# Hybrid SSM and attention block with a mixture-of-experts feed-forward

A Trainium2 kernel in raw Bass, and a series of changes to it. Each change is traced through the code, then its result is given.

The kernel runs one block on 256 tokens of width 1024: an input projection, a state-space branch with a GLU, an attention branch, their merged output projection, and a routed feed-forward over 32 experts. SP streams weight pieces through four `stream` slots and the experts' weights through `ring`, PE multiplies and transposes into eight PSUM banks, ACT and DVE evacuate and transform, and Pool builds constants and tables. The experts run as software-pipelined blocks of 64 token slots; `block_work` of block `i` also gathers block `i + 1` and combines block `i - 1`, and extra blocks run at the end for experts with more than 64 tokens. Every order between engines is made by hand with counting semaphores, which the loops wait for at values computed from the block index.

## The inputs

The reference program's inputs, by name, type and shape:

~~~text
x: float32 [1, 256, 1024]
norm1_gain: float32 [1, 1024]
w_in: float32 [1, 1024, 5632]
lambda_re: float32 [1, 32, 64]
lambda_im: float32 [1, 32, 64]
log_dt: float32 [1, 32]
ssm_b_re: float32 [1, 32, 64, 16]
ssm_b_im: float32 [1, 32, 64, 16]
ssm_c_re: float32 [1, 32, 16, 64]
ssm_c_im: float32 [1, 32, 16, 64]
ssm_d: float32 [1, 32, 16]
w_glu: float32 [1, 512, 512]
b_glu: float32 [1, 512]
q_norm_gain: float32 [1, 64]
k_norm_gain: float32 [1, 64]
lambda_q1: float32 [1, 64]
lambda_k1: float32 [1, 64]
lambda_q2: float32 [1, 64]
lambda_k2: float32 [1, 64]
subln_gain: float32 [1, 128]
w_proj_ssm: float32 [1, 512, 1024]
w_proj_attn: float32 [1, 1024, 1024]
w_out: float32 [1, 1024, 1024]
norm2_gain: float32 [1, 1024]
w_router: float32 [1, 1024, 32]
b_router: float32 [1, 32]
w_exp1: float32 [1, 32, 1024, 2048]
b_exp1: float32 [1, 32, 2048]
w_exp2: float32 [1, 32, 1024, 1024]
b_exp2: float32 [1, 32, 1024]
~~~

## The kernel

This version passes the check below. Parts that the changes do not touch are left out, as marked.

~~~python
import math
from contextlib import ExitStack
import concourse.bass as bass
from concourse import mybir
ALU = mybir.AluOpType
ACT = mybir.ActivationFunctionType
AX = mybir.AxisListType
F32 = mybir.dt.float32
I32 = mybir.dt.int32
P = 128
D = 1024
S = 256
TT = S // P
KT = D // P
SW = 512
CT = SW // P
NST = 16
HEADS = 8
E = 32
FF = 1024
SLOT = 64
N = 512
EPS = 1e-5
LAMBDA_INIT = 0.8 - 0.6 * math.exp(-0.3 * 0)
SCALE = 0.125
MASKED = -1e30
MAGIC = 1.5 * 2.0 ** 23
# ... lines 28 to 33 left out
MAX_EXTRA = 16
W1P, W2P = 8, 4
LRE, LIM, LDT, G1, BG, DS, SG, QG, KG, G2 = 0, 32, 64, 96, 104, 108, 112, 113, 114, 115
P_GLU, P_PSSM, P_PATT, P_WOUT, N_PIECES = 22, 23, 25, 29, 33
SSM_AT = {4: [0], 5: [1], 6: [2], 7: [3], 8: [4], 9: [5], 10: [6, 7], 11: [8, 9], 12: [10, 11, 12], 13: [13, 14, 15]}
def hybrid_block(nc, t, out):
    x_d, w_in_d = t["x"], t["w_in"]
    ctx = ExitStack()
    with ctx:
        def sb(name, shape, dt=F32):
            return ctx.enter_context(nc.sbuf_tensor(name, shape, dt))
        def sem(name):
            return ctx.enter_context(nc.semaphore(name))
        bank01 = ctx.enter_context(nc.psum_tensor("bank01", [P, 2, N], F32))
        bank23 = ctx.enter_context(nc.psum_tensor("bank23", [P, 2, N], F32))
        bank = [bank01[:, 0, :], bank01[:, 1, :], bank23[:, 0, :], bank23[:, 1, :]]
        t_bank = ctx.enter_context(nc.psum_tensor("t_bank", [P, N], F32))
        y_bank = ctx.enter_context(nc.psum_tensor("y_bank", [P, N], F32))
        pair = ctx.enter_context(nc.psum_tensor("pair", [P, 2, N], F32))
# ... lines 53 to 154 left out
        turn_base = sem("turn_base")
        piece_used = sem("piece_used")
        chunk_read = sem("chunk_read")
        qk_sq = sem("qk_sq")
# ... lines 159 to 183 left out
        z_ready = sem("z_ready")
        glu_ps = sem("glu_ps")
        glu_sig = sem("glu_sig")
        sout_ready = sem("sout_ready")
        gates_sig = sem("gates_sig")
        merged_s = sem("merged_s")
        mT_ps = sem("mT_ps")
        mT_ready = sem("mT_ready")
        x1_ready = sem("x1_ready")
        x1_std = sem("x1_std")
        x1_sq = sem("x1_sq")
        h2_ready = sem("h2_ready")
        h2T_ps = sem("h2T_ps")
        h2T_ready = sem("h2T_ready")
        logit_ps = sem("logit_ps")
        top_ready = sem("top_ready")
        gexp = sem("gexp")
        picked = sem("picked")
        rank_ps = sem("rank_ps")
        gates_ready = sem("gates_ready")
        gT_ps = sem("gT_ps")
        gT_ready = sem("gT_ready")
        bias2_ps = sem("bias2_ps")
        acc_ready = sem("acc_ready")
        table_ready = sem("table_ready")
        w1_used = sem("w1_used")
        w2_used = sem("w2_used")
        sel_ready = sem("sel_ready")
        selg_ready = sem("selg_ready")
        xg_ps = sem("xg_ps")
        xT_ready = sem("xT_ready")
        hid_ps = sem("hid_ps")
        g_ready = sem("g_ready")
        hid_read = sem("hid_read")
        um_ready = sem("um_ready")
        sig_ready = sem("sig_ready")
        act_ready = sem("act_ready")
        actT_ps = sem("actT_ps")
        actT_ready = sem("actT_ready")
        put_ps = sem("put_ps")
        put_ready = sem("put_ready")
        y_ready = sem("y_ready")
        comb_ps = sem("comb_ps")
        added = sem("added")
        ps_xg, ps_act, ps_y, ps_put = bank[2], bank[3], t_bank, y_bank
        def col(a, n=1):
            return stat[:, a:a + n]
# ... lines 231 to 243 left out
        def stream_source(i):
            def cut(w, kh, n):
                return w[512 * kh:512 * kh + 512, N * n:N * n + N].rearrange("(k p) n -> p k n", p=P)
            if i < P_GLU:
                return cut(w_in_d[0], i % 2, i // 2)
            if i == P_GLU:
                return cut(t["w_glu"][0], 0, 0)
            if i < P_PATT:
                return cut(t["w_proj_ssm"][0], 0, i - P_PSSM)
            if i < P_WOUT:
                return cut(t["w_proj_attn"][0], (i - P_PATT) % 2, (i - P_PATT) // 2)
            return cut(t["w_out"][0], (i - P_WOUT) % 2, (i - P_WOUT) // 2)
        def w1_source(e, k):
            return t["w_exp1"][0, bass.ds(e, 1), P * k:P * k + P, :].rearrange("e p n -> p (e n)")
        def w2_source(e, m):
            return t["w_exp2"][0, bass.ds(e, 1), 2 * P * m:2 * P * m + 2 * P, :].rearrange("e (k p) n -> p (e k) n", p=P)
        def ring_w2(m):
            return ring[:, W1P + m, :].rearrange("p (k n) -> p k n", k=2)
        @block.sync
        def _(sp):
            sp.dma_start(x_acc[:, :, :], x_d[0].rearrange("(t p) n -> p t n", p=P)).then_inc(x_in, 16)
            def stream_piece(i):
                if i >= 4:
                    sp.wait_ge(piece_used, i - 3)
                sp.dma_start(stream[:, i % 4, :].rearrange("p (k n) -> p k n", k=4),
                             stream_source(i)).then_inc(piece_in[i % 4], 16)
            for i in range(6):
                stream_piece(i)
            for k in range(2):
                sp.dma_start(ring[:, k, :], w1_source(0, k)).then_inc(w1_in[k], 16)
            for i in range(6, 18):
                stream_piece(i)
            sp.wait_ge(xs_ready, NST)
            for m in range(W2P):
                sp.dma_start(ring_w2(m), w2_source(0, m)).then_inc(w2_in[m], 16)
            sp.dma_start(b2_sb, t["b_exp2"][0]).then_inc(b2_in, 16)
            for i in range(18, P_PATT):
                stream_piece(i)
            sp.wait_ge(oT_ps, 4)
            for k in range(2, W1P):
                sp.dma_start(ring[:, k, :], w1_source(0, k)).then_inc(w1_in[k], 16)
            for i in range(P_PATT, N_PIECES):
                stream_piece(i)
            sp.wait_ge(piece_used, N_PIECES)
            sp.dma_start(b1_row, t["b_exp1"][0, 0:1, :]).then_inc(b1_in, 16)
            def load_block(i, e):
                for k in range(W1P):
                    sp.wait_ge(w1_used, (i - 1) * W1P + k + 1)
                    sp.dma_start(ring[:, k, :], w1_source(e, k)).then_inc(w1_in[k], 16)
                sp.wait_ge(hid_ps, i)
                sp.dma_start(b1_row, t["b_exp1"][0, bass.ds(e, 1), :]).then_inc(b1_in, 16)
                for m in range(W2P):
                    sp.wait_ge(w2_used, (i - 1) * W2P + m + 1)
                    sp.dma_start(ring_w2(m), w2_source(e, m)).then_inc(w2_in[m], 16)
            with sp.Fori(1, E) as e:
                load_block(e, e)
            sp.wait_ge(table_ready, 1)
            extra = sp.value_load(table[0:1, 0:1], min_val=0, max_val=MAX_EXTRA)
            with sp.If(extra > 0):
                with sp.Fori(0, extra) as j:
                    e = sp.value_load(table[0:1, bass.ds(j + 2, 1)], min_val=0, max_val=E - 1)
                    load_block(j + E, e)
            sp.wait_ge(added, (extra + E) * 2)
            sp.dma_start(out[0].rearrange("(t p) n -> p t n", p=P), x_acc[:, :, :]).then_inc(out_in, 16)
            sp.wait_ge(out_in, 16)
        @block.gpsimd
        def _(pool):
            n_step = [0]
            def step(ins):
                n_step[0] += 1
                ins.then_inc(pool_step, 1)
                pool.wait_ge(pool_step, n_step[0])
            nc.gpsimd.memset(prow[:, :], 0.0).then_inc(zeroed, 1)
            nc.gpsimd.memset(att[:, 0:2048], 0.0).then_inc(zeroed, 1)
            step(nc.gpsimd.memset(ones[:, :], 1.0))
            step(nc.gpsimd.memset(ident[:, :], 0.0))
            nc.gpsimd.affine_select(out=ident[:, :], in_=ident[:, :], compare_op=ALU.not_equal, fill=1.0, base=0,
                                    pattern=[[-1, P]], channel_multiplier=1).then_inc(consts, 1)
            nc.gpsimd.affine_select(out=before[:, :], in_=ones[:, :], compare_op=ALU.is_gt, fill=0.0, base=0,
                                    pattern=[[1, P]], channel_multiplier=-1).then_inc(consts, 1)
            step(nc.gpsimd.memset(causal[:, :, :], 0.0))
            for b in (0, 2):
                nc.gpsimd.affine_select(out=causal[:, b, :], in_=causal[:, b, :], compare_op=ALU.is_ge, fill=MASKED,
                                        base=0, pattern=[[-1, P]], channel_multiplier=1).then_inc(consts, 1)
            nc.gpsimd.iota(iota[:, :], pattern=[[1, 5 * SLOT]], base=0, channel_multiplier=0,
                           allow_small_or_imprecise_dtypes=True).then_inc(consts, 1)
            pool.wait_ge(turn_base, 1)
            for half in range(2):
                js = slice(8 * half, 8 * half + 8)
                for n, pr, pi in ((64, "t1", "t2"), (128, "th", "thk")):
                    def wide(name):
                        return sm[name][:, js].unsqueeze(2).to_broadcast([P, 8, n])
# ... lines 336 to 347 left out
        def _(act):
# ... lines 349 to 388 left out
            for r in range(2):
                nc.scalar.copy(bT[:, :, r, :], pair[:, r, :].rearrange("p (c n) -> p c n", c=CT)).then_inc(bT_ready, 1)
            act.wait_ge(sin_in, 1)
            nc.scalar.activation(sm["sh"], sm["thr"], ACT.Sin, scale=0.5).then_inc(sin_ready, 1)
            nc.scalar.activation(sm["ch"], sm["thr"], ACT.Sin, scale=0.5, bias=half_pi).then_inc(sin_ready, 1)
            def copy_t(dst, ps, gain=None, view=None):
                if gain is None:
                    nc.scalar.copy(dst, ps).then_inc(t_read, 1)
                else:
                    nc.scalar.activation(dst, ps, ACT.Identity, scale=gain).then_inc(t_read, 1)
            for c in range(7):
                act.wait_ge(piece_used, 2 * c + 2)
                b = 2 * (c % 2)
                if c == 0:
# ... lines 403 to 426 left out
            for h in range(HEADS):
# ... lines 428 to 434 left out
                if h % 2:
                    c = 7 + h // 2
                    g = h // 2
                    act.wait_ge(piece_used, 2 * c + 2)
                    if h == 1:
                        act.wait_ge(turns_ready, 2)
# ... lines 441 to 443 left out
                act.wait_ge(aT_ps, h + 1)
                nc.scalar.copy(aT, t_bank[:, 0:384].rearrange("p (b n) -> p b n", b=3)).then_inc(aT_ready, 1)
                act.wait_ge(o_ps, h + 1)
                for qt in range(2):
# ... lines 448 to 457 left out
            for ct in range(CT):
                if ct < 2:
                    act.wait_ge(glu_ps, 1)
                else:
                    act.wait_ge(piece_used, P_GLU + 1)
                nc.scalar.activation(glu_g[:, S * ct:S * ct + S], pair[:, ct // 2, S * (ct % 2):S * (ct % 2) + S], ACT.Sigmoid,
                                     bias=pcol[:, BG + ct:BG + ct + 1]).then_inc(glu_sig, 1)
# ... lines 465 to 488 left out
            act.wait_ge(gT_ps, 1)
            nc.scalar.copy(gateT[:, :], t_bank[0:E, 0:S]).then_inc(gT_ready, 1)
            def block_work(i):
                act.wait_ge(g_ready, i + 1)
                nc.scalar.activation(s_act, g_act, ACT.Sigmoid, scale=1.702).then_inc(sig_ready, 1)
                act.wait_ge(actT_ps, i + 1)
                nc.scalar.copy(actT, ps_act[:, :].rearrange("p (j n) -> p j n", j=4)).then_inc(actT_ready, 1)
                act.wait_ge(put_ps, i + 1)
                nc.scalar.copy(put, ps_put[:, 0:S]).then_inc(put_ready, 1)
                act.wait_ge(w2_used, (i + 1) * W2P)
                nc.scalar.copy(y_sb, ps_y[:, :]).then_inc(y_ready, 1)
# ... lines 500 to 508 left out
        def _(dve):
            V = nc.vector
            n_step = [0]
            def mark(ins):
                n_step[0] += 1
                ins.then_inc(dve_step, 1)
            def sync():
                dve.wait_ge(dve_step, n_step[0])
            def step(ins):
                mark(ins)
                sync()
            def mul(out, a, b):
                return V.tensor_tensor(out, a, b, ALU.mult)
# ... lines 522 to 530 left out
            dve.wait_ge(pcol_ps, 1)
            V.tensor_copy(pcol[:, :], t_bank[:, 0:P]).then_inc(pcol_ready, 1)
            dve.wait_ge(pcol_ready, 1)
            step(V.tensor_scalar(sub_gain, pcol[:, SG:SG + 1], 1.0 - LAMBDA_INIT, None, ALU.mult))
# ... lines 535 to 539 left out
            def exponential(x):
                step(V.tensor_scalar(sm[x], sm[x], -100.0, 88.0, ALU.max, ALU.min))
                step(V.tensor_scalar(sm["k"], sm[x], LOG2E, MAGIC, ALU.mult, ALU.add))
                step(V.tensor_scalar(sm["k"], sm["k"], MAGIC, -127.0, ALU.subtract, ALU.max))
                step(V.scalar_tensor_tensor(sm["r"], sm["k"], -LN2_HI, sm[x], ALU.mult, ALU.add))
                step(V.scalar_tensor_tensor(sm["r"], sm["k"], -LN2_LO, sm["r"], ALU.mult, ALU.add))
                mark(V.tensor_scalar(sm["pw"].bitcast(I32), sm["k"], 127.0, 2.0 ** 23, ALU.add, ALU.mult))
                step(V.tensor_scalar(sm["q"], sm["r"], 1.0 / 8, 1.0, ALU.mult, ALU.add))
                for n in (7, 6, 5, 4, 3, 2):
                    step(mul(sm["q"], sm["q"], sm["r"]))
                    step(V.tensor_scalar(sm["q"], sm["q"], 1.0 / n, 1.0, ALU.mult, ALU.add))
                step(mul(sm["q"], sm["q"], sm["r"]))
# ... lines 552 to 600 left out
                def wide(name):
                    return sm[name].unsqueeze(2).to_broadcast([P, NST, n])
# ... lines 603 to 616 left out
            dve.wait_ge(c_ps, 2)
            cre = t_bank[:, :].rearrange("p (j n) -> p j n", j=NST)
            cim = y_bank[:, :].rearrange("p (j n) -> p j n", j=NST)
            w = [tmp[:, i, :, :].rearrange("p a n -> p (a n)").rearrange("p (j n) -> p j n", j=NST) for i in range(3)]
# ... lines 621 to 635 left out
            def state_tile(j):
                if j == 0:
                    dve.wait_ge(turns_ready, 1)
                if j == 8:
                    dve.wait_ge(turns_ready, 2)
                rot = turn[:, j, :, :]
                src = pair[:, j % 2, :].rearrange("p (r n) -> p r n", r=2)
                a, b, v = tmp[:, 0, :, :], tmp[:, 1, :, :], tmp[:, 2, :, :]
                decay = sm["mag"][:, j:j + 1].to_broadcast([P, S])
                dve.wait_ge(bu_ps, j + 1)
                mark(mul(a, rot, src))
                mul(b, rot, src[:, ::-1, :]).then_inc(bu_read, 1)
                dve.wait_ge(bu_read, j + 1)
                sync()
                mark(V.tensor_tensor(v[:, 0, :], a[:, 0, :], a[:, 1, :], ALU.add))
                mark(V.tensor_tensor(v[:, 1, :], b[:, 0, :], b[:, 1, :], ALU.subtract))
                sync()
                for r in range(2):
                    mark(V.tensor_tensor_scan(a[:, r, :], decay, v[:, r, :], 0.0, ALU.mult, ALU.add))
                sync()
                mark(mul(b, rot, a))
                mark(mul(v, rot, a[:, ::-1, :]))
                sync()
                if j >= 2:
                    dve.wait_ge(y_ps, j - 1)
                mark(V.tensor_tensor(x_state[:, j % 2, 0, :], b[:, 0, :], b[:, 1, :], ALU.subtract))
                V.tensor_tensor(x_state[:, j % 2, 1, :], v[:, 0, :], v[:, 1, :], ALU.add).then_inc(xs_ready, 1)
                dve.wait_ge(xs_ready, j + 1)
                sync()
            def ssm_out(ct):
                dve.wait_ge(y_ps, 4 * ct + 4)
                if ct == 0:
                    dve.wait_ge(t_read, 2)
                V.scalar_tensor_tensor(yT[:, ct, :], uT[:, ct, :], pcol[:, DS + ct:DS + ct + 1],
                                       y_bank[:, S * (ct % 2):S * (ct % 2) + S], ALU.mult, ALU.add).then_inc(y_read, 1)
            def norm_qk(c):
                dve.wait_ge(qk_sq, 2 * c)
                V.tensor_reduce(n_ss, sq.rearrange("p t (g d) -> p (t g) d", d=64), AX.X, ALU.add).then_inc(qk_ss, 1)
                dve.wait_ge(qk_std, c)
                step(V.reciprocal(n_rs, n_std))
                if c >= 2:
                    dve.wait_ge(t_ps, 2 * c)
                for tt in range(TT):
                    mul(qn[:, tt, :].rearrange("p (g d) -> p g d", d=64),
                        bank[2 * (c % 2) + tt].rearrange("p (g d) -> p g d", d=64),
                        n_rs[:, 8 * tt:8 * tt + 8].unsqueeze(2).to_broadcast([P, 8, 64])).then_inc(qk_n, 1)
            y_done = 0
            for p in range(2, 14):
                if p % 2 and 1 <= p // 2 <= 4:
                    norm_qk(p // 2)
                for j in SSM_AT.get(p, []):
                    state_tile(j)
                    if j % 4 == 1 and j > 4:
                        ssm_out(y_done)
                        y_done += 1
            ssm_out(3)
            V.tensor_scalar(lam_sum, lam_sum, 1.0, None, ALU.mult).then_inc(nmax, 1)
            dve.wait_ge(act_step, 3)
            step(V.tensor_tensor(neg_lam, lam_exp[:, 1:2], lam_exp[:, 0:1], ALU.subtract))
            step(V.tensor_scalar(neg_lam, neg_lam, LAMBDA_INIT, None, ALU.subtract))
            dve.wait_ge(t_ps, 10)
            dve.wait_ge(y_read, 4)
            yf = yT.rearrange("p c n -> p (c n)")
            step(mul(glu_a, yf, yf))
            step(V.tensor_scalar(glu_a, glu_a, 0.044715, 1.0, ALU.mult, ALU.add))
            mul(glu_a, glu_a, yf).then_inc(gel_in, 1)
            for h in range(HEADS):
                dve.wait_ge(s_ps, h + 1)
                for m in range(2):
                    for qt in range(2):
                        cs = slice(0, 128) if qt == 0 else slice(128, 384)
                        cf = causal[:, :, :].rearrange("p b n -> p (b n)")
                        ins = V.tensor_tensor_reduce(out=masked[:, m, cs], in0=pair[:, m, cs], in1=cf[:, cs], scale=1.0,
                                                     scalar=-3e38, op0=ALU.add, op1=ALU.max,
                                                     accum_out=s_max[:, 2 * m + qt:2 * m + qt + 1])
# ... lines 711 to 737 left out
            for a, first in ((0, P_PSSM), (1, P_PATT)):
                for n in range(2):
                    dve.wait_ge(piece_used, first + (a + 1) * (n + 1))
                    for tt in range(TT):
                        g = sg[:, a, tt, N * n:N * n + N]
# ... lines 743 to 747 left out
            for n in range(2):
                dve.wait_ge(piece_used, P_WOUT + 2 * (n + 1))
                for tt in range(TT):
                    ps = pair[:, tt, :] if n == 0 else bank[tt]
                    xs = x_acc[:, tt, N * n:N * n + N]
                    V.tensor_tensor(xs, xs, ps, ALU.add).then_inc(x1_ready, 1)
# ... lines 754 to 759 left out
            dve.wait_ge(logit_ps, 1)
            mark(V.tensor_tensor(logit[:, 1, :], t_bank[:, E:2 * E], misc[:, 0, :], ALU.add))
            step(V.tensor_tensor(logit[:, 0, :], t_bank[:, 0:E], misc[:, 0, :], ALU.add))
            for tt in range(TT):
                mark(V.max(top8[:, tt, :], logit[:, tt, :]))
# ... lines 765 to 774 left out
            for tt in range(TT):
                mark(V.tensor_tensor_scan(cum[:, tt, :], ones[:, 0:E], eq[:, tt, :], 0.0, ALU.mult, ALU.add))
            sync()
            for tt in range(TT):
# ... lines 779 to 798 left out
            sync()
            def slots(e, base):
                return [(iota[:, bass.ds(base, SLOT)], rank_m[:, tt, bass.ds(e, 1)], gate[:, tt, bass.ds(e, 1)])
                        for tt in range(TT)]
            def select(i, e, base):
                if not (isinstance(i, int) and i == 0):
                    dve.wait_ge(xg_ps, i)
                for tt, (at, rank, _) in enumerate(slots(e, base)):
                    V.tensor_scalar(sel[:, tt, :], at, rank, None, ALU.is_equal).then_inc(sel_ready, 1)
            def take_x(i):
                dve.wait_ge(xg_ps, i + 1)
                mul(xT, ps_xg.rearrange("p (k n) -> p k n", k=KT),
                    pcol[:, G2:G2 + KT].unsqueeze(2).to_broadcast([P, KT, SLOT])).then_inc(xT_ready, 1)
            def add_block(i, tt):
                dve.wait_ge(comb_ps, 2 * i + tt + 1)
                acc = x_acc[:, tt, :].rearrange("p (b n) -> p b n", b=2)
                V.tensor_tensor(acc, acc, pair[:, :, :], ALU.add).then_inc(added, 1)
            select(0, 0, 0)
            for tt in range(TT):
                dve.wait_ge(bias2_ps, tt + 1)
                acc = x_acc[:, tt, :].rearrange("p (b n) -> p b n", b=2)
                V.tensor_tensor(acc, acc, pair[:, :, :], ALU.add).then_inc(acc_ready, 1)
            dve.wait_ge(acc_ready, 2)
            take_x(0)
            def block_work(i, e, base, first, last):
                if not last:
                    select(i + 1, i + 1, 0)
                if not (isinstance(i, int) and i == 0):
                    dve.wait_ge(put_ps, i)
                for tt, (at, rank, g) in enumerate(slots(e, base)):
                    for c in range(2):
                        V.tensor_scalar(sel_g[:, tt, SLOT * c:SLOT * c + SLOT], at, rank, g, ALU.is_equal,
                                        ALU.mult).then_inc(selg_ready, 1)
                dve.wait_ge(hid_ps, i + 1)
                hid = bank01[:, :, :].rearrange("p b (n w) -> p b n w", w=2)
                ga, ua = (v.rearrange("p (b n) -> p b n", b=2) for v in (g_act, u_act))
                V.tensor_scalar(ga, hid[:, :, :, 0], 7.0, None, ALU.min).then_inc(g_ready, 1)
                V.tensor_scalar(ua, hid[:, :, :, 1], 7.0, -7.0, ALU.min, ALU.max).then_inc(hid_read, 1)
                dve.wait_ge(g_ready, i + 1)
                dve.wait_ge(hid_read, i + 1)
                V.scalar_tensor_tensor(u_act, u_act, 1.0, g_act, ALU.add, ALU.mult).then_inc(um_ready, 1)
                dve.wait_ge(um_ready, i + 1)
                dve.wait_ge(sig_ready, i + 1)
                mul(u_act, u_act, s_act).then_inc(act_ready, 1)
                if not last:
                    take_x(i + 1)
                if not first:
                    add_block(i - 1, 0)
                    add_block(i - 1, 1)
            block_work(0, 0, 0, True, False)
            for c in range(3):
                mark(V.tensor_scalar(flag[:, E * c:E * c + E], counts[0:1, :], float(SLOT * (c + 1)), None, ALU.is_gt))
                mark(V.memset(flag_b[:, E * c:E * c + E], float(SLOT * (c + 1))))
            sync()
            step(V.tensor_tensor_scan(flag_pos, ones[0:1, 0:96], flag, 0.0, ALU.mult, ALU.add))
            mark(V.tensor_copy(table_f[:, 0:1], flag_pos[:, 95:96]))
            mark(V.tensor_copy(table_f[:, 1:2], flag_pos[:, 95:96]))
# ... lines 856 to 866 left out
            with dve.Fori(1, E - 1) as i:
                block_work(i, i, 0, False, False)
            block_work(E - 1, E - 1, 0, False, True)
            add_block(E - 1, 0)
            add_block(E - 1, 1)
            dve.wait_ge(table_ready, 1)
            extra = dve.value_load(table[0:1, 0:1], min_val=0, max_val=MAX_EXTRA)
            with dve.If(extra > 0):
                with dve.Fori(0, extra) as j:
                    e = dve.value_load(table[0:1, bass.ds(j + 2, 1)], min_val=0, max_val=E - 1)
                    base = dve.value_load(table[0:1, bass.ds(j + 2 + MAX_EXTRA, 1)], min_val=0, max_val=3 * SLOT)
                    i = j + E
                    select(i, e, base)
                    take_x(i)
                    block_work(i, e, base, True, True)
                    add_block(i, 0)
                    add_block(i, 1)
        @block.tensor
        def _(pe):
            T = nc.tensor
# ... lines 887 to 894 left out
            pe.wait_ge(prow_ready, 1)
            T.transpose(t_bank[:, 0:P], prow[:, :], ident[:, :]).then_inc(pcol_ps, 1)
            pe.wait_ge(bc_in, 16 * 20)
            for r in range(2):
                for ct in range(CT):
                    ins = T.transpose(pair[:, r, P * ct:P * ct + P],
                                      b_raw[:, r, 4 * ct:4 * ct + 4, :].rearrange("p j c -> p (j c)"), ident[:, :])
                ins.then_inc(b_ps, 1)
# ... lines 903 to 907 left out
            def piece(i):
                pe.wait_ge(piece_in[i % 4], 16 * (i // 4 + 1))
                return stream[:, i % 4, :].rearrange("p (k n) -> p k n", k=4)
            def products(i, lhs, k0, outs, start, stop):
                w_ = piece(i)
                for tt in range(TT):
                    for k in range(4):
                        ins = T.matmul(outs[tt], lhs[:, k0 + k, P * tt:P * tt + P], w_[:, k, :], start=start and k == 0,
                                       stop=stop and k == 3)
                ins.then_inc(piece_used, 1)
            def in_piece(i):
                c = i // 2
                if i % 2 == 0:
                    if c == 2:
                        pe.wait_ge(chunk_read, 2)
                        pe.wait_ge(hT_act, 4)
                    elif c in (3, 4, 5, 6):
                        pe.wait_ge(qk_n, 2 * (c - 2))
                    elif c > 6:
                        pe.wait_ge(chunk_read, 2 + 2 * (c - 6))
                products(i, hT, 4 * (i % 2), bank[2 * (c % 2):2 * (c % 2) + 2], i % 2 == 0, i % 2 == 1)
            def transposes(c):
                pe.wait_ge(qk_n, 2 * c)
                for r in range(2):
                    pe.wait_ge(t_read, 2 * c + r)
                    for hh in range(2):
                        for tt in range(TT):
                            ins = T.transpose(t_bank[:, S * hh + P * tt:S * hh + P * tt + P],
                                              qn[:, tt, P * (2 * r + hh):P * (2 * r + hh) + P], ident[:, :])
                    ins.then_inc(t_ps, 1)
            def inputs(j):
                ct, jj = j // 4, j % 4
                if j >= 2:
                    pe.wait_ge(bu_read, j - 1)
                if j == 0:
                    pe.wait_ge(bT_ready, 2)
                    pe.wait_ge(t_read, 2)
                for r in range(2):
                    ins = T.matmul(pair[:, j % 2, S * r:S * r + S], bT[32 * jj:32 * jj + 32, ct, r, :],
                                   uT[32 * jj:32 * jj + 32, ct, :], start=True, stop=True, tile_position=(32 * jj, 0))
                ins.then_inc(bu_ps, 1)
            def outputs(j):
                ct, jj = j // 4, j % 4
                pe.wait_ge(xs_ready, j + 1)
                if jj == 0 and ct >= 1:
                    pe.wait_ge(y_read, ct)
                for r in range(2):
                    ins = T.matmul(y_bank[32 * jj:32 * jj + 32, S * (ct % 2):S * (ct % 2) + S], cT[:, r, j, :],
                                   x_state[:, j % 2, r, :], start=(r == 0), stop=(r == 1), tile_position=(0, 32 * jj))
                ins.then_inc(y_ps, 1)
            pe.wait_ge(hT_dve, 4)
            pe.wait_ge(hT_act, 4)
            for p in range(14):
                in_piece(p)
                if p == 2:
                    pe.wait_ge(chunk_read, 2)
                    pe.wait_ge(cT_ready, 2)
                    for ps, c0 in ((t_bank, 0), (y_bank, 2)):
                        for ct in (c0, c0 + 1):
                            for tt in range(TT):
                                ins = T.transpose(ps[:, S * (ct - c0) + P * tt:S * (ct - c0) + P * tt + P],
                                                  u_tok[:, tt, P * ct:P * ct + P], ident[:, :])
                        ins.then_inc(t_ps, 1)
                if p % 2 == 0 and 2 <= p // 2 <= 5:
                    transposes(p // 2 - 1)
                for j in SSM_AT.get(p, []):
# ... lines 974 to 978 left out
            def scores(h):
# ... lines 980 to 984 left out
                for qt in range(2):
                    for m in range(2):
                        a = slice(64 * m, 64 * m + 64)
                        ins = T.matmul(pair[:, m, 128 * qt:128 * qt + 128 * (qt + 1)], qT[a, h, P * qt:P * qt + P],
                                       kT[a, h, 0:P * (qt + 1)], start=(qt == 0), stop=True, tile_position=(64 * m, 0),
                                       skip_group_check=True)
                ins.then_inc(s_ps, 1)
            def mix(h):
                pe.wait_ge(a_ready, 2 * h + 2)
                if h >= 1:
                    pe.wait_ge(aT_ready, h)
                for b in range(3):
                    ins = T.transpose(t_bank[:, P * b:P * b + P], a_mix[:, P * b:P * b + P], ident[:, :])
                ins.then_inc(aT_ps, 1)
            def values(h):
                pe.wait_ge(aT_ready, h + 1)
                if h == 0:
                    pe.wait_ge(y_read, 4)
                    pe.wait_ge(chunk_read, 6)
                else:
                    pe.wait_ge(o_read, 4 * h)
                hs = slice(P * h, P * h + P)
                T.matmul(y_bank[:, 0:P], aT[:, 0, :], v_tok[:, 0, hs], start=True, stop=True)
                T.matmul(y_bank[:, P:2 * P], aT[:, 1, :], v_tok[:, 0, hs], start=True, stop=False)
                T.matmul(y_bank[:, P:2 * P], aT[:, 2, :], v_tok[:, 1, hs], start=False, stop=True).then_inc(o_ps, 1)
            scores(0)
            for h in range(HEADS):
                in_piece(14 + h)
                mix(h)
                if h + 1 < HEADS:
                    scores(h + 1)
                values(h)
            pe.wait_ge(o_norm, 2)
            pe.wait_ge(chunk_read, 14)
            for b in range(4):
                for h in (2 * b, 2 * b + 1):
                    for tt in range(TT):
                        ins = T.transpose(bank[b][:, S * (h % 2) + P * tt:S * (h % 2) + P * tt + P],
                                          o_tok[:, tt, P * h:P * h + P], ident[:, :])
                ins.then_inc(oT_ps, 1)
            pe.wait_ge(z_ready, 1)
            w_ = piece(P_GLU)
            for co in range(CT):
                for k in range(CT):
                    ins = T.matmul(pair[:, co // 2, S * (co % 2):S * (co % 2) + S], w_[:, k, P * co:P * co + P], zT[:, k, :],
                                   start=(k == 0), stop=(k == 3))
                if co == 1:
                    ins.then_inc(glu_ps, 1)
            ins.then_inc(piece_used, 1)
            pe.wait_ge(sout_ready, 1)
            pe.wait_ge(oT_ready, 4)
            for n in range(2):
                products(P_PSSM + n, zT, 0, bank[2 * n:2 * n + 2], True, True)
            for n in range(2):
                pe.wait_ge(merged_s, 2 * n + 2)
                for kh in range(2):
                    products(P_PATT + 2 * n + kh, oT, 4 * kh, bank[2 * n:2 * n + 2], kh == 0, kh == 1)
            pe.wait_ge(merged_s, 10)
            for b in range(4):
                for k in (2 * b, 2 * b + 1):
                    for tt in range(TT):
                        ins = T.transpose(bank[b][:, S * (k % 2) + P * tt:S * (k % 2) + P * tt + P],
                                          merged[:, tt, P * k:P * k + P], ident[:, :])
                ins.then_inc(mT_ps, 1)
            pe.wait_ge(mT_ready, 4)
            for n in range(2):
                for kh in range(2):
                    outs = [pair[:, 0, :], pair[:, 1, :]] if n == 0 else bank[0:2]
                    products(P_WOUT + 2 * n + kh, hT, 4 * kh, outs, kh == 0, kh == 1)
            pe.wait_ge(h2_ready, 2)
            for b in range(4):
                for k in (2 * b, 2 * b + 1):
                    for tt in range(TT):
# ... lines 1058 to 1061 left out
            for tt in range(TT):
                for k in range(KT):
                    ins = T.matmul(t_bank[:, E * tt:E * tt + E], hT[:, k, P * tt:P * tt + P], w_r[:, k, :], start=(k == 0),
                                   stop=(k == KT - 1))
            ins.then_inc(logit_ps, 1)
            pe.wait_ge(picked, 1)
            pick = route[:, 5, :, :]
            T.matmul(y_bank[:, 0:E], before[:, :], pick[:, 0, :], start=True, stop=True)
            T.matmul(y_bank[:, E:2 * E], ones[:, :], pick[:, 0, :], start=True, stop=False)
            T.matmul(y_bank[:, E:2 * E], before[:, :], pick[:, 1, :], start=False, stop=True)
            T.matmul(y_bank[:, 2 * E:3 * E], ones[:, :], pick[:, 0, :], start=True, stop=False)
            T.matmul(y_bank[:, 2 * E:3 * E], ones[:, :], pick[:, 1, :], start=False, stop=True).then_inc(rank_ps, 1)
            pe.wait_ge(gates_ready, 2)
            for tt in range(TT):
                ins = T.transpose(t_bank[0:E, P * tt:P * tt + P], route[:, 1, tt, :], ident[:, :])
            ins.then_inc(gT_ps, 1)
            def gather(i):
                pe.wait_ge(sel_ready, 2 * i + 2)
                for k in range(KT):
                    for tt in range(TT):
                        ins = T.matmul(ps_xg[:, SLOT * k:SLOT * k + SLOT], h2[:, tt, P * k:P * k + P], sel[:, tt, :],
                                       start=(tt == 0), stop=(tt == 1))
                ins.then_inc(xg_ps, 1)
            def combine(i, tt):
                if tt == 0:
                    pe.wait_ge(y_ready, i + 1)
                    pe.wait_ge(put_ready, i + 1)
                if not (isinstance(i, int) and i == 0 and tt == 0):
                    pe.wait_ge(added, 2 * i + tt)
                for c in range(2):
                    h = slice(SLOT * c, SLOT * c + SLOT)
                    ins = T.matmul(pair[:, c, :], put[h, P * tt:P * tt + P], y_sb[h, :], start=True, stop=True,
                                   tile_position=(SLOT * c, 0))
                ins.then_inc(comb_ps, 1)
            gather(0)
            pe.wait_ge(gT_ready, 1)
            pe.wait_ge(b2_in, 16)
            for tt in range(TT):
                if tt:
                    pe.wait_ge(acc_ready, 1)
                for c in range(2):
                    ins = T.matmul(pair[:, c, :], gateT[:, P * tt:P * tt + P], b2_sb[:, N * c:N * c + N], start=True, stop=True)
                ins.then_inc(bias2_ps, 1)
            pe.wait_ge(acc_ready, 2)
            def block_work(i, first, last):
                later = not (isinstance(i, int) and i == 0)
                pe.wait_ge(xT_ready, i + 1)
                if later:
                    pe.wait_ge(hid_read, i)
                order = (0, 2, 1, 3)
                for k in range(W1P):
                    pe.wait_ge(w1_in[k], (i + 1) * 16)
                    for n in order:
                        h = SLOT * (n // 2)
                        ins = T.matmul(bank01[h:h + SLOT, n % 2, :], xT[:, k, :], ring[:, k, N * n:N * n + N], start=(k == 0),
                                       stop=False)
                    ins.then_inc(w1_used, 1)
                pe.wait_ge(b1_in, (i + 1) * 16)
                for n in order:
                    h = SLOT * (n // 2)
                    ins = T.matmul(bank01[h:h + SLOT, n % 2, :], ones[0:1, 0:SLOT], b1_row[:, N * n:N * n + N], start=False,
                                   stop=True)
                ins.then_inc(hid_ps, 1)
                if not last:
                    gather(i + 1)
                if not first:
                    combine(i - 1, 0)
                pe.wait_ge(act_ready, i + 1)
                for j in range(4):
                    ins = T.transpose(ps_act[:, P * j:P * j + P], u_act[:, P * j:P * j + P], ident[:, :])
                ins.then_inc(actT_ps, 1)
                if not first:
                    combine(i - 1, 1)
                pe.wait_ge(selg_ready, 4 * i + 4)
                if later:
                    pe.wait_ge(put_ready, i)
                for tt in range(TT):
                    ins = T.transpose(ps_put[:, P * tt:P * tt + P], sel_g[:, tt, :], ident[:, :])
                ins.then_inc(put_ps, 1)
                pe.wait_ge(actT_ready, i + 1)
                if later:
                    pe.wait_ge(y_ready, i)
                for m in range(W2P):
                    pe.wait_ge(w2_in[m], (i + 1) * 16)
                    for f in (2 * m, 2 * m + 1):
                        for c in range(2):
                            h = SLOT * c
                            ins = T.matmul(ps_y[h:h + SLOT, :], actT[:, f % 4, SLOT * (f // 4):SLOT * (f // 4) + SLOT],
                                           ring_w2(m)[:, f % 2, N * c:N * c + N], start=(f == 0), stop=(f == KT - 1))
                    ins.then_inc(w2_used, 1)
            block_work(0, True, False)
            with pe.Fori(1, E - 1) as i:
                block_work(i, False, False)
            block_work(E - 1, False, True)
            combine(E - 1, 0)
            combine(E - 1, 1)
            pe.wait_ge(table_ready, 1)
            extra = pe.value_load(table[0:1, 0:1], min_val=0, max_val=MAX_EXTRA)
            with pe.If(extra > 0):
                with pe.Fori(0, extra) as j:
                    i = j + E
                    gather(i)
                    block_work(i, True, True)
                    combine(i, 0)
                    combine(i, 1)
_INS = ["x", "norm1_gain", "w_in", "lambda_re", "lambda_im", "log_dt", "ssm_b_re", "ssm_b_im", "ssm_c_re", "ssm_c_im",
# ... lines 1168 to 1170 left out
def kernel(**inputs):
# ... lines 1172 to 1177 left out
    for name in _INS:
        a = _np.ascontiguousarray(inputs[name])
        arrays[f"in_{name}"] = a
        tensors[name] = nc.dram_tensor(f"in_{name}", a.shape, _mybir.dt.from_np(a.dtype), kind="ExternalInput").ap()
    out = nc.dram_tensor("out", (1, S, D), _mybir.dt.from_np(_np.dtype("float32")), kind="ExternalOutput").ap()
# ... lines 1183 to 1186 left out
~~~

## The check

Each version is built for the chip and then run in the instruction-level simulator with its race detector on. The run must end, and the outputs must be finite and agree with the reference within bounds. A version can fail by a data race (a PSUM bank conflict among them), a semaphore race, a deadlock, NaN or inf, wrong values, a read of memory that it has not written, or a refusal by the build. The simulator fills memory that was never written with NaN and refuses most reads of bytes that still belong to an earlier tile.

## Change 1, to the kernel above

~~~diff
--- before.py
+++ after.py
@@ -204,7 +204,6 @@
         gT_ps = sem("gT_ps")
         gT_ready = sem("gT_ready")
         bias2_ps = sem("bias2_ps")
-        acc_ready = sem("acc_ready")
         table_ready = sem("table_ready")
         w1_used = sem("w1_used")
         w2_used = sem("w2_used")
@@ -303,7 +302,7 @@
                 with sp.Fori(0, extra) as j:
                     e = sp.value_load(table[0:1, bass.ds(j + 2, 1)], min_val=0, max_val=E - 1)
                     load_block(j + E, e)
-            sp.wait_ge(added, (extra + E) * 2)
+            sp.wait_ge(added, (extra + E + 1) * 2)
             sp.dma_start(out[0].rearrange("(t p) n -> p t n", p=P), x_acc[:, :, :]).then_inc(out_in, 16)
             sp.wait_ge(out_in, 16)
         @block.gpsimd
@@ -817,8 +816,8 @@
             for tt in range(TT):
                 dve.wait_ge(bias2_ps, tt + 1)
                 acc = x_acc[:, tt, :].rearrange("p (b n) -> p b n", b=2)
-                V.tensor_tensor(acc, acc, pair[:, :, :], ALU.add).then_inc(acc_ready, 1)
-            dve.wait_ge(acc_ready, 2)
+                V.tensor_tensor(acc, acc, pair[:, :, :], ALU.add).then_inc(added, 1)
+            dve.wait_ge(added, 2)
             take_x(0)
             def block_work(i, e, base, first, last):
                 if not last:
@@ -1086,8 +1085,7 @@
                 if tt == 0:
                     pe.wait_ge(y_ready, i + 1)
                     pe.wait_ge(put_ready, i + 1)
-                if not (isinstance(i, int) and i == 0 and tt == 0):
-                    pe.wait_ge(added, 2 * i + tt)
+                pe.wait_ge(added, 2 * i + tt + 2)
                 for c in range(2):
                     h = slice(SLOT * c, SLOT * c + SLOT)
                     ins = T.matmul(pair[:, c, :], put[h, P * tt:P * tt + P], y_sb[h, :], start=True, stop=True,
@@ -1098,11 +1096,10 @@
             pe.wait_ge(b2_in, 16)
             for tt in range(TT):
                 if tt:
-                    pe.wait_ge(acc_ready, 1)
+                    pe.wait_ge(added, 1)
                 for c in range(2):
                     ins = T.matmul(pair[:, c, :], gateT[:, P * tt:P * tt + P], b2_sb[:, N * c:N * c + N], start=True, stop=True)
                 ins.then_inc(bias2_ps, 1)
-            pe.wait_ge(acc_ready, 2)
             def block_work(i, first, last):
                 later = not (isinstance(i, int) and i == 0)
                 pe.wait_ge(xT_ready, i + 1)
~~~

The two bias additions now raise `added` in place of the removed `acc_ready`, the waits on `added` in `combine` and SP grow by two, and PE's wait before `block_work` goes. Two things are to be checked: whether every wait on `added` counts the bias additions along with the blocks', and whether PE leaves `pair` unwritten from the second bias product until DVE has read it.

DVE raises `added` once per `tt` in the bias loop, then twice per block in `add_block`. The first `add_block` needs `comb_ps` at 1, and `combine(0, 0)` itself waits for `added` at 2. So `dve.wait_ge(added, 2)` and PE's `pe.wait_ge(added, 1)` can be met by bias additions alone. `combine` asks for `2 * i + tt + 2`: two bias additions, two for each earlier block, and `tt` of its own. SP asks for `(extra + E + 1) * 2`, which is 2 + 64 + 2·extra, the number of all additions. Every wait takes account of the new raises.

After the second bias product PE enters `block_work(0, True, False)`, which opens with a wait for `xT_ready` at 1. `take_x(0)` gives that raise, and DVE issues it behind `dve.wait_ge(added, 2)`, when both additions have read `pair`. Block 0 itself writes `bank01`, `bank[2]`, `bank[3]`, `y_bank` and `t_bank`. The next writer of `pair` is `combine(0, 0)`, which also waits for `added` at 2. `pair` stays untouched until it has been read.

Verdict: it passes the check.

Result: the version passed the check.

## Change 2, to the kernel above

~~~diff
--- before.py
+++ after.py
@@ -1102,7 +1102,6 @@
                 for c in range(2):
                     ins = T.matmul(pair[:, c, :], gateT[:, P * tt:P * tt + P], b2_sb[:, N * c:N * c + N], start=True, stop=True)
                 ins.then_inc(bias2_ps, 1)
-            pe.wait_ge(acc_ready, 2)
             def block_work(i, first, last):
                 later = not (isinstance(i, int) and i == 0)
                 pe.wait_ge(xT_ready, i + 1)
~~~

PE no longer waits for `acc_ready` at 2 between the bias products and its first `block_work`. Two things are to be checked: whether PE's wait on `xT_ready` at 1 implies that both bias additions have finished reading `pair`, and whether `combine(0, 0)`, which `added` does not hold back, writes `pair` only after that wait.

For each `tt` DVE waits for `bias2_ps` at `tt + 1`, adds `pair[:, :, :]` into `x_acc` and raises `acc_ready`, which ends at 2. `dve.wait_ge(acc_ready, 2)` stands between these additions and `take_x(0)`, whose multiply raises `xT_ready` to 1. The Trainium skill's page "PSUM — Partial Sum Buffer" states that an update attached to an engine instruction fires on its completion, so 2 means that both reads of `pair` are over. PE's `block_work(0, True, False)` opens with `pe.wait_ge(xT_ready, i + 1)`, a wait for 1, and so inherits that order. The second bias product is still held by `pe.wait_ge(acc_ready, 1)`.

Block 0 has `first` true and calls no `combine`. Its own outputs go to `bank01`, `bank[2]`, `bank[3]`, `y_bank` and `t_bank`, all separate from `pair`. Index 0 reaches `combine` in the `Fori` trip with `i` = 1, where the count `2 * i + tt` is 0 and holds nothing. That call also waits for `y_ready` at 1, which ACT raises after `w2_used` reaches 4, the end of block 0's products. The write of `pair` therefore follows the `xT_ready` wait.

Verdict: it passes the check.

Result: the version passed the check.

## Change 3, on top of change 1

~~~diff
--- before.py
+++ after.py
@@ -204,6 +204,7 @@
         gT_ps = sem("gT_ps")
         gT_ready = sem("gT_ready")
         bias2_ps = sem("bias2_ps")
+        acc_ready = sem("acc_ready")
         table_ready = sem("table_ready")
         w1_used = sem("w1_used")
         w2_used = sem("w2_used")
@@ -302,7 +303,7 @@
                 with sp.Fori(0, extra) as j:
                     e = sp.value_load(table[0:1, bass.ds(j + 2, 1)], min_val=0, max_val=E - 1)
                     load_block(j + E, e)
-            sp.wait_ge(added, (extra + E + 1) * 2)
+            sp.wait_ge(added, (extra + E) * 2)
             sp.dma_start(out[0].rearrange("(t p) n -> p t n", p=P), x_acc[:, :, :]).then_inc(out_in, 16)
             sp.wait_ge(out_in, 16)
         @block.gpsimd
@@ -684,7 +685,7 @@
                     norm_qk(p // 2)
                 for j in SSM_AT.get(p, []):
                     state_tile(j)
-                    if j % 4 == 1 and j > 4:
+                    if j % 4 == 2 and j > 4:
                         ssm_out(y_done)
                         y_done += 1
             ssm_out(3)
@@ -1100,6 +1101,7 @@
                 for c in range(2):
                     ins = T.matmul(pair[:, c, :], gateT[:, P * tt:P * tt + P], b2_sb[:, N * c:N * c + N], start=True, stop=True)
                 ins.then_inc(bias2_ps, 1)
+            pe.wait_ge(acc_ready, 2)
             def block_work(i, first, last):
                 later = not (isinstance(i, int) and i == 0)
                 pe.wait_ge(xT_ready, i + 1)
~~~

The change declares `acc_ready` again with a PE wait for 2 before `block_work`, lowers SP's final `added` count by two, and moves the `ssm_out` calls inside the loop one state tile later. Two things are to be checked: whether `state_tile(6)` can pass its `y_ps` wait before `ssm_out(0)` raises `y_read`, and whether some instruction raises `acc_ready` to 2.

`SSM_AT` gives tile 5 at `p` 9 and tiles 6 and 7 at `p` 10. The first `j` with `j % 4 == 2 and j > 4` is 6, so DVE issues `ssm_out(0)` behind `state_tile(6)`. That tile contains `dve.wait_ge(y_ps, j - 1)`, a wait for 5. PE raises `y_ps` once per `outputs(j)` with `j` ascending, so the fifth raise is that of `outputs(4)`. There `jj` is 0 and `ct` is 1, and `pe.wait_ge(y_read, ct)` asks for the raise of `ssm_out(0)`.

`outputs(0)` to `outputs(3)` bring `y_ps` to 4. PE stops in `outputs(4)` with `y_read` at 0; DVE stops in `state_tile(6)` with `y_ps` at 4 of 5, in front of `ssm_out(0)`. Neither can move.

The version it starts from does not declare `acc_ready`, so nothing in it raises that semaphore, and the diff adds a wait for 2 without a raise. That wait could never pass either, and SP's lowered count is two short of all additions. Both lie behind the state-space loop, so the circle is met first.

Verdict: it deadlocks.

Result: the version deadlocked.

~~~text
DeadlockException: Deadlock detected!
simulate(): machine quiescent with 55 timeline(s) still parked — deadlock:
  core 0 I-1239: parked on SemWait { wait: SyncWait { sync_type: semaphore, id: 155, ant_name: Some("y_ps"), wait_mode: sem_ge_imm, wait_value: Some(5), wait_reg: None }, receive_overhead_ns: 7 }
  core 0 I-1240: parked on DeviceAcquire { device: Engine { engine: DVE, component: WAIT_STAGE }, role: OTHER, parts: DeviceParts { mask: 65535, mode: 0 } }
  core 0 I-1243: parked on DeviceAcquire { device: Engine { engine: DVE, component: WAIT_STAGE }, role: OTHER, parts: DeviceParts { mask: 65535, mode: 0 } }
  core 0 I-2157: parked on DeviceAcquire { device: Engine { engine: PE, component: WAIT_STAGE }, role: OTHER, parts: DeviceParts { mask: 65535, mode: 0 } }
[cut]
~~~
